# A change to a kernel

A Trainium2 kernel in Tile. Each change is traced through the code before it is run; then its result is given, and at the end why.

## The inputs

From the reference program:

~~~python
D_MODEL = 1024
BATCH = 1
SEQ = 1024
DEPTH = 2
DEC_BATCH = 8
DEC_SEQ = 16
PAST_LEN = 256
CHUNK = 64
N_A_LAYERS = max(1, DEPTH // 2)
N_B_LAYERS = DEPTH - N_A_LAYERS
HEAD_DIM = 64
FOX_HEADS = D_MODEL // HEAD_DIM
SWA_Q_HEADS = D_MODEL // HEAD_DIM
SWA_KV_HEADS = SWA_Q_HEADS // 4
SWA_GROUP = SWA_Q_HEADS // SWA_KV_HEADS
WINDOW = 128
WIN_CHUNKS = WINDOW // CHUNK
Q_BLOCK = 128
D_FF = -(-(8 * D_MODEL) // (3 * 256)) * 256
PLE_DIM = 256
EPS = 1e-6
SCALE = HEAD_DIM ** -0.5
kernel_name = 'yoco_fox_swa_sink_streaming_step'
_drawn_inputs = setup_inputs
def setup_inputs(seed: int = 0) -> dict:
    key = jax.random.key(seed)
    it = iter(jax.random.split(key, 40))
    f32 = jnp.float32
    D = D_MODEL
    def nrm(shape, scale=1.0):
        return jax.random.normal(next(it), shape, f32) * scale
    def gain(shape):
        return 1.0 + 0.02 * nrm(shape)
    swa_buf = min(WINDOW, PAST_LEN)
    return {
        'x_prompt': nrm((BATCH, SEQ, D)),
        'x_sample': nrm((DEC_BATCH, DEC_SEQ, D)),
        'cache_fox_k': nrm((N_A_LAYERS, DEC_BATCH, PAST_LEN, FOX_HEADS, HEAD_DIM)),
        'cache_fox_v': nrm((N_A_LAYERS, DEC_BATCH, PAST_LEN, FOX_HEADS, HEAD_DIM)),
        'cache_fox_logf': jax.nn.log_sigmoid(4.0 + nrm((N_A_LAYERS, DEC_BATCH, PAST_LEN, FOX_HEADS))),
        'cache_swa_k': nrm((DEC_BATCH, swa_buf, SWA_KV_HEADS, HEAD_DIM)),
        'cache_swa_v': nrm((DEC_BATCH, swa_buf, SWA_KV_HEADS, HEAD_DIM)),
        'p_prompt': nrm((DEPTH, BATCH, SEQ, PLE_DIM)),
        'p_sample': nrm((DEPTH, DEC_BATCH, DEC_SEQ, PLE_DIM)),
        'norm_mix_pre': gain((DEPTH, D)),
        'norm_mix_post': gain((DEPTH, D)),
        'norm_ffn_pre': gain((DEPTH, D)),
        'norm_ffn_post': gain((DEPTH, D)),
        'fox_w_in': nrm((N_A_LAYERS, D, 3 * FOX_HEADS * HEAD_DIM + FOX_HEADS), D ** -0.5),
        'fox_b_f': jnp.linspace(1.0, 6.0, FOX_HEADS, dtype=f32)[None, :] + 0.01 * nrm((N_A_LAYERS, FOX_HEADS)),
        'fox_w_out': nrm((N_A_LAYERS, FOX_HEADS * HEAD_DIM, D), (FOX_HEADS * HEAD_DIM) ** -0.5),
        'swa_w_q': nrm((N_B_LAYERS, D, SWA_Q_HEADS * HEAD_DIM), D ** -0.5),
        'swa_sinks': nrm((N_B_LAYERS, SWA_Q_HEADS), 0.5),
        'swa_w_out': nrm((N_B_LAYERS, SWA_Q_HEADS * HEAD_DIM, D), (SWA_Q_HEADS * HEAD_DIM) ** -0.5),
        'kv_norm': gain((D,)),
        'swa_w_kv': nrm((D, 2 * SWA_KV_HEADS * HEAD_DIM), D ** -0.5),
        'ffn_w_gate': nrm((DEPTH, D, D_FF), D ** -0.5),
        'ffn_w_up': nrm((DEPTH, D, D_FF), D ** -0.5),
        'ffn_w_down': nrm((DEPTH, D_FF, D), D_FF ** -0.5),
        'ple_norm': gain((DEPTH, D)),
        'ple_w_gate': nrm((DEPTH, D, D), D ** -0.5),
        'ple_b_gate': nrm((DEPTH, D), 0.02),
        'ple_w_proj': nrm((DEPTH, PLE_DIM, D), PLE_DIM ** -0.5),
    }
def setup_inputs(seed=0):
    import zlib
    import numpy as np
    out = dict(_drawn_inputs(seed))
    spreads = {}
    factors = {'norm_ffn_pre': 2.679,
     'norm_ffn_post': 3.822,
     'swa_sinks': 48.658,
     'kv_norm': 23.084,
     'ple_norm': 200.0,
     'ple_b_gate': 200.0}
    for name, (base, spread) in spreads.items():
        noise = np.random.default_rng([zlib.crc32(name.encode()), seed]).standard_normal(out[name].shape)
        drawn = base * np.exp(spread * noise) if base else spread * noise
        out[name] = __import__('jax').numpy.asarray(drawn.astype(out[name].dtype))
    for name, factor in factors.items():
        out[name] = (out[name] * factor).astype(out[name].dtype)
    return out
~~~

## The kernel

This version passes the check below. Parts that the changes do not touch are left out, as marked.

~~~python
from contextlib import ExitStack
import numpy as np
import concourse.bass as bass
import concourse.tile as tile
from concourse import mybir
from concourse._compat import with_exitstack
F32 = mybir.dt.float32
F32R = mybir.dt.float32r
I32 = mybir.dt.int32
AF = mybir.ActivationFunctionType
ALU = mybir.AluOpType
MULT, ADD, SUB, MIN = ALU.mult, ALU.add, ALU.subtract, ALU.min
P = 128
D = 1024
KT = 8
SEQ = 1024
T = 1152
C = 384
NC3 = 3
H = 16
HD = 64
NB = 8
FFT = 22
BIG = 1e30
EPS = 1e-6
# ... lines 26 to 31 stand in the diff
def tile_kernel(ctx: ExitStack, tc: tile.TileContext, i, o, upto=99):
    nc = tc.nc
# ... lines 34 to 50 stand in the diff
    pp_d = dr.tile([2, D, T], F32, name="pp_d")
    h_d = dr.tile([D, T], F32, name="h_d")
    q2_d = dr.tile([D, T], F32, name="q2_d")
# ... lines 54 to 61 stand in the diff
    def round_r(eng, out, in_):
        if eng == "a":
            nc.scalar.copy(out, in_)
        elif eng == "v":
            nc.vector.tensor_copy(out, in_)
        else:
            nc.gpsimd.tensor_scalar(out, in_, 1.0, 1.0, op0=MULT, op1=MULT)
# ... lines 69 to 76 stand in the diff
            n = src.shape[-1]
            raw = wp.tile([P, 1024], F32, name="wraw", tag="wraw", bufs=2)
            nc.sync.dma_start(raw[:, :n], src)
            if gain is not None:
                k0, nk = gain[1], gain[2]
# ... lines 82 to 89 stand in the diff
        def get(self, k):
            while len(self.done) < min(len(self.specs), k + 1 + self.ahead):
                self.load(len(self.done))
            return self.done[k]
    def units(ap, gain=None):
        return [(ap[u], None if gain is None else (gain[0], *gain[1](u))) for u in range(ap.shape[0])]
    def mm3(ps, w, a, first, last):
        nc.tensor.matmul(ps, w[0], a[0], start=first, stop=False)
        nc.tensor.matmul(ps, w[0], a[1], start=False, stop=False)
        nc.tensor.matmul(ps, w[1], a[0], start=False, stop=last)
    def feat(ps, unit, a, nk=KT):
        hi = unit[0].rearrange("p (k c) -> p k c", c=P)
        lo = unit[1].rearrange("p (k c) -> p k c", c=P)
        for k in range(nk):
            mm3(ps, (hi[:, k, :], lo[:, k, :]), (a[0][:, k, :], a[1][:, k, :]),
                k == 0, k == nk - 1)
    def stats(src):
        acc = tp.tile([P, C], F32, name="acc", tag="acc", bufs=1)
        for k in range(KT):
            if k == 0:
                nc.scalar.activation(acc, src[:, k, :], AF.Square)
                continue
            sq = tp.tile([P, C], F32, name="sq", tag="sq", bufs=2)
# ... lines 113 to 118 stand in the diff
                             start=True, stop=True)
        v = tp.tile([R3, P], F32, name="rv", tag="rv", bufs=2)
        t = tp.tile([R3, P], F32, name="rt", tag="rt", bufs=2)
        y = tp.tile([R3, P], F32, name="ry", tag="ry", bufs=2)
        nc.vector.tensor_scalar(v, ps[:R3, :P], 1.0 / D, EPS, op0=MULT, op1=ADD)
        nc.vector.tensor_scalar(t.bitcast(I32), v.bitcast(I32), 1, None, op0=ALU.logical_shift_right)
        nc.vector.tensor_scalar(y.bitcast(I32), t.bitcast(I32), -1.0, RSQRT_MAGIC, op0=MULT, op1=ADD)
        for _ in range(3):
# ... lines 127 to 132 stand in the diff
                             start=j == 0, stop=j == 2)
        r = tp.tile([P, C], F32, name="rr", tag="rr", bufs=2)
        nc.scalar.copy(r, pr[:, :C])
        return r
    def normed(src, r, g):
        hi, lo = act_slot(F32R, "ahi"), act_slot(F32R, "alo")
        for k in range(KT):
            tmp = tp.tile([P, C], F32, name="tmp", tag="tmp", bufs=2)
            if g is None:
                nc.vector.tensor_tensor(tmp, src[:, k, :], r, MULT)
            else:
                nc.vector.scalar_tensor_tensor(tmp, src[:, k, :], gains[:, g, k:k + 1], r, MULT, MULT)
            round_r("a", hi[:, k, :], tmp)
            low_part(lo[:, k, :], tmp, hi[:, k, :])
        return hi, lo
# ... lines 148 to 158 left out
    def fm(dram, c):
        return dram[:, c * C:(c + 1) * C].rearrange("(k p) t -> p k t", p=P)
    def residual(y, r, g, hsrc, c):
        hv = fm(hsrc, c)
        for k in range(KT):
            st = tp.tile([P, C], F32, name="st", tag="st", bufs=2)
# ... lines 165 to 179 stand in the diff
        xt = act_slot(F32, "x")
        for k in range(0, KT, 2):
            dmaq[(k // 2) % 2].dma_start(xt[:, k:k + 2, :], fm(xT, c)[:, k:k + 2, :])
        return xt
    def ple_project(l, pw, c):
        praw, w2 = pw
        cs = slice(c * C, (c + 1) * C)
        phl = tp.tile([P, 2, 2, C], F32R, name="phl", tag="phl")
        round_r("a", phl[:, 0], praw[:, :, cs])
        low_part(phl[:, 1], praw[:, :, cs], phl[:, 0])
        for f in range(KT):
            fs = slice(f * P, (f + 1) * P)
            ps = psmm.tile([P, 512], F32, name="ps", tag="mm")
            for k, w in enumerate(w2):
                mm3(ps[:, :C], (w[0][:, fs], w[1][:, fs]), (phl[:, 0, k], phl[:, 1, k]),
                    k == 0, k == 1)
# ... lines 196 to 213 stand in the diff
    Wv = Weights(units(i["w_va"]) + units(i["w_vb"]) + units(i["w_vc"]))
# ... lines 215 to 220 stand in the diff
            for k in range(KT):
                if us[k // 2] is None:
                    us[k // 2] = Wv.get(4 * piece + k // 2)
                hi, lo = us[k // 2]
                ws = slice((k % 2) * n, (k % 2 + 1) * n)
                nc.tensor.matmul(ps[:, :n], ahi[:, k, ts], hi[:, ws], start=k == 0, stop=False)
                nc.tensor.matmul(ps[:, :n], ahi[:, k, ts], lo[:, ws], start=False, stop=False)
                nc.tensor.matmul(ps[:, :n], alo[:, k, ts], hi[:, ws], start=False, stop=k == KT - 1)
            ev = tp.tile([P, C], F32, name="ev", tag="ev", bufs=4)
# ... lines 230 to 234 left out
        if piece == 0:
# ... lines 236 to 245 left out
            nc.vector.tensor_tensor(s_, s_, e_, MULT)
            nc.vector.tensor_tensor(t_, s_, s_, MULT)
            nc.vector.tensor_scalar(e_, t_, 2.0 / 17, None, op0=MULT)
            for n_ in (15, 13, 11, 9, 7, 5, 3):
                nc.vector.scalar_tensor_tensor(e_, e_, 2.0 / n_, t_, ADD, MULT)
# ... lines 251 to 256 stand in the diff
            for half in range(2):
                ps = psmm.tile([P, 512], F32, name="ps", tag="mm")
                lo_t, hi_t = half * 512, half * 512 + 512
                blks = [j for j in range(NB) if j * P < hi_t]
                for j in blks:
                    t0 = max(lo_t, j * P)
# ... lines 263 to 273 left out
            nc.vector.tensor_tensor(nlf, lf[:, 8, :].unsqueeze(1).to_broadcast([P, 8, H]),
                                    bd.unsqueeze(2).to_broadcast([P, 8, H]), MULT)
            ps = psmm.tile([P, 512], F32, name="ps", tag="mm")
            nc.tensor.matmul(ps[:, :272], clf[:, 0, :], tri[:, :272], start=True, stop=False)
            nc.tensor.matmul(ps[:, 128:272], clf[:, 1, :], tri[:, :144], start=False, stop=False)
            nc.tensor.matmul(ps[:, 256:272], nlf.rearrange("p b h -> p (b h)"), tri16, start=False, stop=True)
# ... lines 280 to 301 stand in the diff
    pT = ph.enter_context(tc.tile_pool(name="pT", bufs=2, space=PSUM))
    pV = ph.enter_context(tc.tile_pool(name="pV", bufs=1, space=PSUM))
    cmask = tp.tile([P, P], F32, name="cmask", tag="cmask")
    nc.sync.dma_start(cmask, i["cmask"])
    oc = [act_slot(F32, "oc") for _ in range(NC3)]
    def split_dup(src_rows, name):
        raw = wp.tile([P, SEQ], F32, name=name, tag="wraw", bufs=2)
# ... lines 309 to 340 left out
            kc = tp.tile([P, 4, 256], F32, name="kc", tag="kc", bufs=1)
            nc.sync.dma_start(kc, i["ckT"][b, g * 512:(g + 1) * 512, :].rearrange("(k p) t -> p k t", p=P))
            vc = tp.tile([P, 2, 512], F32, name="vc", tag="vc", bufs=1)
# ... lines 344 to 382 left out
    def prep(hp):
        aux = ap_.tile([P, 3, SEQ], F32, name="aux", tag="act")
        vp = aux[:, 2, :].rearrange("p (j c) -> p j c", c=P)
        nc.sync.dma_start(vp, v_o[:SEQ, hp * P:(hp + 1) * P].rearrange("(j p) c -> p j c", p=P))
        st, FB, FD = [], [], []
        for e in range(2):
            h = 2 * hp + e
            rows = slice(h * HD, (h + 1) * HD)
            s = ap_.tile([P, 3, SEQ], F32R, name="qk", tag="act")
            raw = split_dup(q_d[rows, :SEQ], "qraw")
            round_r("p", s[:, 0, :], raw)
            nc.vector.tensor_tensor(s[HD:, 0, :], raw[HD:, :], s[HD:, 0, :].bitcast(F32), SUB)
            raw = split_dup(kT_o[rows, :SEQ], "kraw")
            round_r("p", s[:, 1, :], raw)
            low_part(s[:, 2, :], raw, s[:, 1, :])
            st.append(s)
            fb = tp.tile([P, SEQ], F32, name="FB", tag="FB", bufs=4)
            nc.sync.dma_start(fb, f_d[h:h + 1, :].to_broadcast([P, SEQ]))
            fd = aux[:, e, :].rearrange("p (j k) -> p j k", k=P)
            nc.gpsimd.tensor_tensor(fd, fb.rearrange("p (j k) -> p j k", k=P),
                                    cmask.unsqueeze(1).to_broadcast([P, NB, P]), ADD)
# ... lines 404 to 410 stand in the diff
            nxt = prep(hp + 1)
        for m in range(4):
# ... lines 413 to 424 stand in the diff
                        ps = pS.tile([P, 512], F32, name="S", tag="S")
                        wm = max(w, 256)
                        for part in (1, 2):
                            nc.tensor.matmul(ps[:, :wm], s[:, 0, qb * P:(qb + 1) * P], s[:, part, k0:k0 + wm],
                                             start=part == 1, stop=part == 2)
                        last = k0 + w == nk
# ... lines 431 to 436 left out
                        for (c0, cw, bias) in pieces:
                            mo = tp.tile([P, 1], F32, name="mn", tag="mn", bufs=8)
# ... lines 439 to 448 left out
                        pt = pT.tile([P, 512], F32, name="pT", tag="T")
# ... lines 450 to 457 left out
            pv = pV.tile([P, 512], F32, name="pV", tag="V")
# ... lines 459 to 476 left out
    def layer_tail(l, oc):
        nonlocal tp, psmm, psst
        ph = ExitStack()
        tp = ph.enter_context(tc.tile_pool(name=f"tpt{l}", bufs=1))
        psmm = ph.enter_context(tc.tile_pool(name=f"mmt{l}", bufs=6, space=PSUM))
        psst = ph.enter_context(tc.tile_pool(name=f"stt{l}", bufs=2, space=PSUM))
        hprev = xT if l == 0 else h_d
        def split_o(c):
            hi, lo = act_slot(F32R, "ohi"), act_slot(F32R, "olo")
            for k in range(KT):
                round_r("a", hi[:, k, :], oc[c][:, k, :])
# ... lines 488 to 496 stand in the diff
        oa = [split_o(c) for c in range(NC3)]
        mix = [None] * NC3
        a = [None] * NC3
        def out_body(f, c, w, last):
            if mix[c] is None:
                mix[c] = act_slot(F32, "mix")
# ... lines 503 to 515 stand in the diff
                specs += [(i["w_gate"][l, f], None), (i["w_up"][l, f], None)]
            specs += [(i["w_down"][l, f], None) for f in (2 * g, 2 * g + 1)]
        W = Weights(specs, ahead=1)
        NG = FFT // 2
        y = [None] * NC3
        b = [None] * NC3
        for g in range(NG):
            u0 = 6 * g
# ... lines 524 to 534 stand in the diff
                hi = tp.tile([P, C], F32R, name="hhi", tag="hhi", bufs=6)
                lo = tp.tile([P, C], F32R, name="hlo", tag="hlo", bufs=6)
                with tc.high_priority(offset=HP):
                    nc.vector.tensor_tensor(hf, sil, pu[:, :C], MULT)
# ... lines 539 to 544 stand in the diff
                wd = [W.get(u0 + 4), W.get(u0 + 5)]
                for f in range(KT):
                    fs = slice(f * P, (f + 1) * P)
                    ps = psmm.tile([P, 512], F32, name="pd", tag="mm")
                    for fi in range(2):
                        mm3(ps[:, :C], (wd[fi][0][:, fs], wd[fi][1][:, fs]), hid[fi, c], fi == 0, fi == 1)
                    if g == 0:
                        nc.scalar.copy(y[c][:, f, :], ps[:, :C])
# ... lines 553 to 567 stand in the diff
                for fi, c in order:
                    gu(fi, c)
                for c in range(NC3):
                    down(c)
        def ple_body(f, c, w, last):
            fs, cs = slice(f * P, (f + 1) * P), slice(c * C, (c + 1) * C)
# ... lines 574 to 579 stand in the diff
            nc.vector.tensor_tensor(gt, gt, pp, MULT)
# ... lines 581 to 611 stand in the diff
            for e in range(2):
                kd = tp.tile([P, C], F32, name="kd", tag="hlo", bufs=6)
                er = slice(e * HD, (e + 1) * HD)
                nc.scalar.copy(kd[:HD, :], ps[er, :C])
                nc.vector.tensor_copy(kd[HD:, :], ps[er, :C])
                kv = 2 * u + e
                round_r("a", Ks[c][:, kv, 0, :], kd)
                low_part(Ks[c][:, kv, 1, :], kd, Ks[c][:, kv, 0, :])
        for blk in range(3):
            ts = slice(blk * P, (blk + 1) * P)
            ps = psmm.tile([P, 512], F32, name="ps", tag="mm")
            for k in range(KT):
                hi, lo = W.get(2 + k // 4)
                ws = slice((k % 4) * 256, (k % 4 + 1) * 256)
# ... lines 626 to 647 stand in the diff
    nc.vector.tensor_scalar(nsk, sk, -1.0, None, op0=MULT)
    skr = tp.tile([P, 2], F32, name="skr", tag="skr")
    nc.sync.dma_start(skr, i["sink_rows"])
    nskr = tp.tile([P, 2], F32, name="nskr", tag="nskr")
    nc.vector.tensor_scalar(nskr, skr, -1.0, None, op0=MULT)
    hm = tp.tile([P, P], F32, name="hm", tag="hm")
    nc.sync.dma_start(hm, i["hm"])
    sel = tp.tile([P, 64], F32, name="sel", tag="sel")
# ... lines 656 to 745 stand in the diff
        nc.vector.memset(z, 0.0)
# ... lines 747 to 753 stand in the diff
        nc.sync.dma_start(zf[:HD, :, 0:16], q2v[:HD, :, bt])
        nc.sync.dma_start(zf[HD:, :, 16:32], q2v[HD:, :, bt])
        kc = tp.tile([P, 2, 144], F32, name="kc", tag="kc", bufs=2)
        nc.sync.dma_start(kc[:, :, :128], i["sckT"][b].rearrange("(u p) t -> p u t", p=P))
        nc.sync.dma_start(kc[:, :, 128:], k2v[:, :, bt])
        vc = tp.tile([P, 256], F32, name="vc", tag="vc", bufs=2)
        nc.sync.dma_start(vc, i["scvf"][b])
        vn = tp.tile([16, 256], F32, name="vn", tag="vn", bufs=2)
        nc.sync.dma_start(vn, sv_o[SEQ + b * 16:SEQ + (b + 1) * 16, :])
# ... lines 763 to 773 stand in the diff
            pts = tp.tile([P, 256], F32, name="pts", tag="pts", bufs=2)
            nc.vector.tensor_copy(pts[:, :P], pt[:, :P])
            nc.scalar.copy(pts[:16, P:256], pt[:16, P:256])
            pv = pV.tile([P, 512], F32, name="sV", tag="V")
# ... lines 778 to 783 stand in the diff
            nc.sync.dma_start(fm(yT, c), oc[c])
        return
    ph, _ = layer_tail(1, oc)
    ph.close()
_OUTS = {
    "yT": (D, T), "kT": (D, T), "v": (T, D), "logf": (T, H), "skT": (256, T), "sv": (T, 256),
# ... lines 790 to 856 left out
    yT, kT, v, lf, skT, sv = (np.asarray(g[n]) for n in ("yT", "kT", "v", "logf", "skT", "sv"))
    y = yT.T
    k = kT.T
    sk = skT.T
# ... lines 861 to 884 left out
~~~

## The check

Each version is built for the chip and then run in the instruction-level simulator with its race detector on. The run must end, and the outputs must be finite and agree with the reference within bounds. A version can fail by a data race, a semaphore race, a deadlock, NaN or inf, wrong values, a read of memory that it has not written, or a refusal by the build. The simulator fills memory that was never written with NaN and refuses most reads of bytes that still belong to an earlier tile. Tile gives a tile its slot at its first write; tiles of one tag take their slots in the order in which the code first writes them, while other ready work may be reordered; a deadlock over slots is found when the kernel is built.

## Change 1, to the kernel above

~~~diff
--- before.py
+++ after.py
@@ -26,6 +26,12 @@
 RSQRT_MAGIC = float(0x5F3759DF)
 ROUND_MAGIC = 12582912.0
 HP = 1000
+def serpentine_order(keep):
+    rest = 8 - keep
+    loads = list(range(8)) + list(range(rest - 1, -1, -1)) + list(range(keep, 8))
+    back = [8 + rest - 1 - f if f < rest else f for f in range(8)]
+    third = [back[f] if f < keep else 8 + rest + f - keep for f in range(8)]
+    return loads, [list(range(8)), back, third]
 (G_MIX0, G_MIX1, G_POST0, G_POST1, G_FFN0, G_FFN1, G_FPOST0, G_FPOST1,
  G_PLE0, G_PLE1, G_KV, B_PLE0, B_PLE1) = range(13)
 @with_exitstack
@@ -34,17 +40,14 @@
     PSUM = bass.MemoryType.PSUM
     cp = ctx.enter_context(tc.tile_pool(name="cp", bufs=1))
     dr = ctx.enter_context(tc.tile_pool(name="dr", bufs=1, space=bass.MemoryType.DRAM))
-    wp = ctx.enter_context(tc.tile_pool(name="wp", bufs=6))
+    wp = ctx.enter_context(tc.tile_pool(name="wp", bufs=3))
     ap_ = ctx.enter_context(tc.tile_pool(name="ap", bufs=9))
     def const(name, shape):
         t = cp.tile(shape, F32, name=name, tag=name)
         nc.sync.dma_start(t, i[name])
         return t
-    gains = const("gains", [P, 13, KT])
-    ident = const("ident", [P, P])
     ones = cp.tile([P, P], F32, name="ones", tag="ones")
     nc.vector.memset(ones, 1.0)
-    row32 = const("row32", [P, 3, P])
     q_d = dr.tile([D, T], F32, name="q_d")
     f_d = dr.tile([H, SEQ], F32, name="f_d")
     fs_d = dr.tile([P, 272], F32, name="fs_d")
@@ -54,8 +57,6 @@
     xT, yT = i["xT"], o["yT"]
     kT_o, v_o, logf_o = o["kT"], o["v"], o["logf"]
     skT_o, sv_o = o["skT"], o["sv"]
-    nc.sync.dma_start(o["sck"], i["swa_ck"])
-    nc.sync.dma_start(o["scv"], i["swa_cv"])
     dmaq = [nc.sync, nc.scalar]
     def act_slot(dt, name):
         return ap_.tile([P, KT, C], dt, name=name, tag="act")
@@ -69,8 +70,8 @@
     def low_part(out, x, hi):
         nc.vector.tensor_tensor(out, x, hi.bitcast(F32), SUB)
     class Weights:
-        def __init__(self, specs, eng="a", ahead=2, gain=None):
-            self.specs, self.eng, self.ahead, self.gain = specs, eng, ahead, gain
+        def __init__(self, specs, eng="a", ahead=2, sets=2):
+            self.specs, self.eng, self.ahead, self.sets = specs, eng, ahead, sets
             self.done = []
         def load(self, k):
             src, gain = self.specs[k]
@@ -82,8 +83,9 @@
                 r3 = raw[:, :n].rearrange("p (k c) -> p k c", k=nk)
                 g = gains[:, gain[0], k0:k0 + nk].unsqueeze(2).to_broadcast([P, nk, n // nk])
                 nc.vector.tensor_tensor(r3, r3, g, MULT)
-            hi = wp.tile([P, 1024], F32R, name="whi", tag="whi")
-            lo = wp.tile([P, 1024], F32R, name="wlo", tag="wlo")
+            t = k % self.sets
+            hi = wp.tile([P, 1024], F32R, name="whi", tag=f"whi{t}")
+            lo = wp.tile([P, 1024], F32R, name="wlo", tag=f"wlo{t}")
             round_r(self.eng, hi[:, :n], raw[:, :n])
             low_part(lo[:, :n], raw[:, :n], hi[:, :n])
             self.done.append((hi, lo))
@@ -113,6 +115,7 @@
             nc.scalar.activation(sq, src[:, k, :], AF.Square)
             nc.vector.tensor_tensor(acc, acc, sq, ADD)
         R3 = 3 * 32
+        yield
         ps = psst.tile([P, 512], F32, name="pstat", tag="st")
         for j in range(3):
             nc.tensor.matmul(ps[32 * j:32 * j + 32, :P], ones[:, :32], acc[:, j * P:(j + 1) * P],
@@ -127,6 +130,7 @@
             nc.vector.tensor_tensor(t, y, y, MULT)
             nc.vector.scalar_tensor_tensor(t, t, -0.5, v, MULT, MULT)
             nc.vector.scalar_tensor_tensor(y, t, 1.5, y, ADD, MULT)
+        yield
         pr = psst.tile([P, 512], F32, name="prms", tag="st")
         for j in range(3):
             nc.tensor.matmul(pr[:, j * P:(j + 1) * P], row32[:R3, j, :], y,
@@ -165,15 +169,30 @@
             nc.sync.dma_start(st, hv[:, k, :])
             nc.vector.scalar_tensor_tensor(y[:, k, :], y[:, k, :], gains[:, g, k:k + 1], r, MULT, MULT)
             nc.vector.tensor_tensor(y[:, k, :], y[:, k, :], st, ADD)
+    class Chains:
+        def __init__(self):
+            self.live = []
+        def add(self, gen):
+            next(gen)
+            self.live.append(gen)
+        def tick(self):
+            for gen in list(self.live):
+                if next(gen, gen) is gen:
+                    self.live.remove(gen)
+        def until(self, ready):
+            while not ready():
+                self.tick()
+    chains = Chains()
     ph = ExitStack()
     tp = ph.enter_context(tc.tile_pool(name="tp1", bufs=1))
     psmm = ph.enter_context(tc.tile_pool(name="mm1", bufs=6, space=PSUM))
     psst = ph.enter_context(tc.tile_pool(name="st1", bufs=2, space=PSUM))
+    def p_load(l, praw, c):
+        cs = slice(c * C, (c + 1) * C)
+        nc.sync.dma_start(praw[:, :, cs], i["pT"][l][:, cs].rearrange("(k p) t -> p k t", p=P))
     def ple_load(l):
         praw = ap_.tile([P, 2, T], F32, name="praw", tag="act")
-        for c in range(NC3):
-            cs = slice(c * C, (c + 1) * C)
-            nc.sync.dma_start(praw[:, :, cs], i["pT"][l][:, cs].rearrange("(k p) t -> p k t", p=P))
+        p_load(l, praw, 0)
         W = Weights(units(i["w_pp"][l]), ahead=0)
         return praw, (W.get(0), W.get(1))
     def x_load(c):
@@ -196,18 +215,34 @@
             ev = tp.tile([P, C], F32, name="ev", tag="ev", bufs=4)
             nc.scalar.copy(ev, ps[:, :C])
             nc.sync.dma_start(pp_d[l][fs, cs], ev)
+            if f % 3 == 2:
+                with tc.high_priority(offset=HP):
+                    chains.tick()
     a = [None] * NC3
     pw = ple_load(0)
-    x0 = [x_load(c) for c in range(NC3)]
+    x0 = [x_load(0)]
+    gains = const("gains", [P, 13, KT])
+    row32 = const("row32", [P, 3, P])
+    p_load(0, pw[0], 1)
+    p_load(0, pw[0], 2)
+    x0 += [x_load(1), x_load(2)]
+    ident = const("ident", [P, P])
+    def first_norm(c):
+        r = yield from stats(x0[c])
+        a[c] = normed(x0[c], r, G_MIX0)
+    with tc.high_priority(offset=HP):
+        chains.add(first_norm(0))
     ple_project(0, pw, 0)
-    a[0] = normed(x0[0], stats(x0[0]), G_MIX0)
     ple_project(0, pw, 1)
+    chains.add(first_norm(1))
     ple_project(0, pw, 2)
-    a[1] = normed(x0[1], stats(x0[1]), G_MIX0)
     pw = ple_load(1)
-    for c in range(NC3):
+    p_load(1, pw[0], 1)
+    p_load(1, pw[0], 2)
+    ple_project(1, pw, 0)
+    chains.add(first_norm(2))
+    for c in range(1, NC3):
         ple_project(1, pw, c)
-    a[2] = normed(x0[2], stats(x0[2]), G_MIX0)
     bf = tp.tile([P, H], F32, name="bf", tag="bf")
     nc.sync.dma_start(bf, i["b_f"].to_broadcast([P, H]))
     lf = tp.tile([P, 9, H], F32, name="lf", tag="lf")
@@ -215,6 +250,7 @@
     for piece, (n, col) in enumerate(((272, 0), (384, 256), (384, 640))):
         us = [Wv.get(4 * piece + u) if u < 3 else None for u in range(4)]
         for blk in range(9):
+            chains.until(lambda: a[blk // 3] is not None)
             ahi, alo = a[blk // 3]
             ts = slice((blk % 3) * P, (blk % 3 + 1) * P)
             ps = psmm.tile([P, 512], F32, name="ps", tag="mm")
@@ -251,6 +287,7 @@
             nc.vector.scalar_tensor_tensor(e_, e_, 2.0, s_, ADD, MULT)
             nc.vector.tensor_tensor(lf, m_, e_, SUB)
             nc.sync.dma_start(logf_o.rearrange("(b p) h -> p b h", p=P), lf)
+        if piece == 1:
             tri = tp.tile([P, 1024], F32, name="tri", tag="tri")
             nc.sync.dma_start(tri, i["tri"])
             fsb = tp.tile([H, SEQ], F32, name="fsb", tag="fsb")
@@ -280,22 +317,7 @@
             fs = tp.tile([P, 272], F32, name="fs", tag="fs")
             nc.scalar.copy(fs, ps[:, :272])
             nc.sync.dma_start(fs_d, fs)
-    Wqk = Weights(units(i["w_qk"]))
-    for u in range(16):
-        for c in range(NC3):
-            ps = psmm.tile([P, 512], F32, name="ps", tag="mm")
-            feat(ps[:, :C], Wqk.get(u), a[c])
-            ev = tp.tile([P, C], F32, name="ev", tag="ev", bufs=4)
-            rows = slice((u // 2) * P, (u // 2 + 1) * P)
-            if u % 2 == 0:
-                nc.scalar.copy(ev, ps[:, :C])
-                nc.sync.dma_start(kT_o[rows, c * C:(c + 1) * C], ev)
-            else:
-                nc.scalar.activation(ev, ps[:, :C], AF.Copy, scale=-(HD ** -0.5))
-                nc.sync.dma_start(q_d[rows, c * C:(c + 1) * C], ev)
     ph.close()
-    if upto < 1:
-        return
     ph = ExitStack()
     tp = ph.enter_context(tc.tile_pool(name="tp2", bufs=1))
     pS = ph.enter_context(tc.tile_pool(name="pS", bufs=5, space=PSUM))
@@ -404,7 +426,24 @@
             FB.append(fb)
             FD.append(fd)
         return vp, st, FB, FD
-    nxt = prep(0)
+    Wqk = Weights(units(i["w_qk"]))
+    for u in range(16):
+        if u == 15:
+            nxt = prep(0)
+        for c in range(NC3):
+            ps = pS.tile([P, 512], F32, name="ps", tag="S")
+            feat(ps[:, :C], Wqk.get(u), a[c])
+            ev = tp.tile([P, C], F32, name="ev", tag="kc" if (3 * u + c) % 2 else "vc", bufs=1)
+            rows = slice((u // 2) * P, (u // 2 + 1) * P)
+            if u % 2 == 0:
+                nc.scalar.copy(ev, ps[:, :C])
+                nc.sync.dma_start(kT_o[rows, c * C:(c + 1) * C], ev)
+            else:
+                nc.scalar.activation(ev, ps[:, :C], AF.Copy, scale=-(HD ** -0.5))
+                nc.sync.dma_start(q_d[rows, c * C:(c + 1) * C], ev)
+    if upto < 1:
+        ph.close()
+        return
     for hp in range(8):
         vp, st, FB, FD = nxt
         if hp < 7:
@@ -413,12 +452,12 @@
             PT = []
             for e in range(2):
                 s = st[e]
-                pt_sb = [wp.tile([P, 4, 256], F32, name="PT", tag="wlo") for _ in range(1 + m // 2)]
+                pt_sb = [wp.tile([P, 4, 256], F32, name="PT", tag=f"wlo{e}") for _ in range(1 + m // 2)]
                 PT.append(pt_sb)
                 for qi in range(2):
                     qb = 2 * m + qi
                     nk = (qb + 1) * P
-                    tt = wp.tile([P, SEQ], F32, name="tt", tag="whi")
+                    tt = wp.tile([P, SEQ], F32, name="tt", tag=f"whi{qi}")
                     mn = None
                     for k0 in range(0, nk, 512):
                         w = min(512, nk - k0)
@@ -488,9 +527,8 @@
                 low_part(lo[:, k, :], oc[c][:, k, :], hi[:, k, :])
             return hi, lo
         def serpentine(ws, body):
-            order = list(range(KT)) + [1, 0] + [6, 7]
-            W = Weights([(ws[f], None) for f in order], ahead=1)
-            at = [list(range(KT)), [9, 8] + list(range(2, KT)), [9, 8, 2, 3, 4, 5, 10, 11]]
+            loads, at = serpentine_order(6)
+            W = Weights([(ws[f], None) for f in loads], ahead=1)
             for c in range(NC3):
                 for f in (range(KT) if c != 1 else reversed(range(KT))):
                     body(f, c, W.get(at[c][f]), (f == KT - 1) if c != 1 else (f == 0))
@@ -503,13 +541,24 @@
             ps = psmm.tile([P, 512], F32, name="ps", tag="mm")
             feat(ps[:, :C], w, oa[c])
             nc.scalar.copy(mix[c][:, f, :], ps[:, :C])
+            chains.tick()
             if last:
-                r = stats(mix[c])
-                residual(mix[c], r, G_POST0 + l, hprev, c)
-                nc.sync.dma_start(fm(h_d, c), mix[c])
-                r = stats(mix[c])
-                a[c] = normed(mix[c], r, G_FFN0 + l)
+                chains.add(after_mix(c))
+        def after_mix(c):
+            r = yield from stats(mix[c])
+            residual(mix[c], r, G_POST0 + l, hprev, c)
+            nc.sync.dma_start(fm(h_d, c), mix[c])
+            r = yield from stats(mix[c])
+            a[c] = normed(mix[c], r, G_FFN0 + l)
+        def after_ffn(c):
+            r = yield from stats(y[c])
+            residual(y[c], r, G_FPOST0 + l, h_d, c)
+            r = yield from stats(y[c])
+            b[c] = normed(y[c], r, G_PLE0 + l)
         serpentine(i["w_out"][l], out_body)
+        if l == 0:
+            nc.sync.dma_start(o["sck"], i["swa_ck"])
+            nc.sync.dma_start(o["scv"], i["swa_cv"])
         specs = []
         for g in range(FFT // 2):
             for f in (2 * g, 2 * g + 1):
@@ -524,11 +573,13 @@
             hid = {}
             def gu(fi, c):
                 wg, wu = W.get(u0 + 2 * fi), W.get(u0 + 2 * fi + 1)
+                chains.until(lambda: a[c] is not None)
                 pg = psmm.tile([P, 512], F32, name="pg", tag="mm")
                 feat(pg[:, :C], wg, a[c])
                 sil = tp.tile([P, C], F32, name="sil", tag="sil", bufs=2)
                 with tc.high_priority(offset=HP):
                     nc.scalar.activation(sil, pg[:, :C], AF.Silu)
+                chains.tick()
                 pu = psmm.tile([P, 512], F32, name="pu", tag="mm")
                 feat(pu[:, :C], wu, a[c])
                 hf = tp.tile([P, C], F32, name="hf", tag="hf", bufs=2)
@@ -539,6 +590,7 @@
                     round_r("a", hi, hf)
                     low_part(lo, hf, hi)
                 hid[fi, c] = (hi, lo)
+                chains.tick()
             def down(c):
                 if g == 0:
                     y[c] = act_slot(F32, "y")
@@ -553,15 +605,14 @@
                     else:
                         with tc.high_priority(offset=HP):
                             nc.vector.tensor_tensor(y[c][:, f, :], y[c][:, f, :], ps[:, :C], ADD)
+                    if f % 4 == 3:
+                        chains.tick()
             if g == NG - 1:
                 for c in range(NC3):
                     gu(0, c)
                     gu(1, c)
                     down(c)
-                    r = stats(y[c])
-                    residual(y[c], r, G_FPOST0 + l, h_d, c)
-                    r = stats(y[c])
-                    b[c] = normed(y[c], r, G_PLE0 + l)
+                    chains.add(after_ffn(c))
             else:
                 order = [(fi, c) for c in range(NC3) for fi in range(2)] if g == 0 else \
                         [(fi, c) for fi in range(2) for c in range(NC3)]
@@ -574,6 +625,7 @@
             pp = tp.tile([P, C], F32, name="pp", tag="hhi", bufs=6)
             nc.sync.dma_start(pp, pp_d[l][fs, cs])
             ps = psmm.tile([P, 512], F32, name="ps", tag="mm")
+            chains.until(lambda: b[c] is not None)
             feat(ps[:, :C], w, b[c])
             gt = tp.tile([P, C], F32, name="gt", tag="hlo", bufs=6)
             nc.scalar.activation(gt, ps[:, :C], AF.Sigmoid, bias=gains[:, B_PLE0 + l, f:f + 1])
@@ -581,31 +633,30 @@
             nc.vector.tensor_tensor(y[c][:, f, :], y[c][:, f, :], gt, ADD)
             if l == 1:
                 nc.sync.dma_start(yT[fs, cs], y[c][:, f, :])
-            elif last:
+            chains.tick()
+            if l == 0 and last:
                 nc.sync.dma_start(fm(h_d, c), y[c])
-                if upto >= 4:
-                    r = stats(y[c])
-                    a2.append(normed(y[c], r, None))
-        a2 = []
+                chains.add(after_ple(c))
+        def after_ple(c):
+            r = yield from stats(y[c])
+            a2[c] = normed(y[c], r, None)
+        a2 = [None] * NC3
         serpentine(i["w_pg"][l], ple_body)
         return ph, a2
     ph, a = layer_tail(0, oc)
-    if upto < 4:
-        ph.close()
-        for c in range(NC3):
-            t = act_slot(F32, "dbg")
-            nc.sync.dma_start(t, fm(h_d, c))
-            nc.sync.dma_start(fm(yT, c), t)
-        return
+    q_loads, q_at = serpentine_order(3)
+    w_q = units(i["w_q2"], (G_MIX1, lambda u: (0, 8)))
     spec = units(i["w_k2"], (G_KV, lambda u: (0, 8))) + units(i["w_v2"], (G_KV, lambda u: (4 * u, 4))) \
-        + units(i["w_q2"], (G_MIX1, lambda u: (0, 8)))
-    W = Weights(spec, ahead=2)
+        + [w_q[u] for u in q_loads]
+    W = Weights(spec, ahead=2, sets=1)
     Ks = [ap_.tile([P, 4, 2, C], F32R, name="Ks", tag="act") for _ in range(NC3)]
     for c in range(NC3):
         cs = slice(c * C, (c + 1) * C)
         for u in range(2):
+            chains.until(lambda: a[c] is not None)
             ps = psmm.tile([P, 512], F32, name="ps", tag="mm")
             feat(ps[:, :C], W.get(u), a[c])
+            chains.tick()
             ev = tp.tile([P, C], F32, name="ev", tag="hhi", bufs=6)
             nc.scalar.copy(ev, ps[:, :C])
             nc.sync.dma_start(skT_o[u * P:(u + 1) * P, cs], ev)
@@ -626,22 +677,16 @@
                 nc.tensor.matmul(ps[:, :256], a[c][0][:, k, ts], hi[:, ws], start=k == 0, stop=False)
                 nc.tensor.matmul(ps[:, :256], a[c][0][:, k, ts], lo[:, ws], start=False, stop=False)
                 nc.tensor.matmul(ps[:, :256], a[c][1][:, k, ts], hi[:, ws], start=False, stop=k == KT - 1)
+            chains.tick()
             ev = tp.tile([P, C], F32, name="ev", tag="hhi", bufs=6)
             nc.scalar.copy(ev[:, :256], ps[:, :256])
             nc.sync.dma_start(sv_o[c * C + blk * P:c * C + (blk + 1) * P, :], ev[:, :256])
-    for u in range(KT):
-        for c in range(NC3):
-            ps = psmm.tile([P, 512], F32, name="ps", tag="mm")
-            feat(ps[:, :C], W.get(4 + u), a[c])
-            ev = tp.tile([P, C], F32, name="ev", tag="hhi", bufs=6)
-            nc.scalar.activation(ev, ps[:, :C], AF.Copy, scale=-(HD ** -0.5))
-            nc.sync.dma_start(q2_d[u * P:(u + 1) * P, c * C:(c + 1) * C], ev)
     ph.close()
     ph = ExitStack()
     tp = ph.enter_context(tc.tile_pool(name="tp8", bufs=1))
-    pS = ph.enter_context(tc.tile_pool(name="pS8", bufs=4, space=PSUM))
+    pS = ph.enter_context(tc.tile_pool(name="pS8", bufs=5, space=PSUM))
     pT = ph.enter_context(tc.tile_pool(name="pT8", bufs=2, space=PSUM))
-    pV = ph.enter_context(tc.tile_pool(name="pV8", bufs=2, space=PSUM))
+    pV = ph.enter_context(tc.tile_pool(name="pV8", bufs=1, space=PSUM))
     sk = tp.tile([P, H], F32, name="sk", tag="sk")
     nc.sync.dma_start(sk, i["sinks"].to_broadcast([P, H]))
     nsk = tp.tile([P, H], F32, name="nsk", tag="nsk")
@@ -656,90 +701,25 @@
     nc.sync.dma_start(sel, i["sel"])
     sab = tp.tile([P, 2, 144], F32, name="sab", tag="sab")
     nc.sync.dma_start(sab, i["sab"].rearrange("u p k -> p u k"))
-    Vs = ap_.tile([P, NB, 256], F32, name="Vs", tag="act")
-    nc.sync.dma_start(Vs, sv_o[:SEQ, :].rearrange("(j p) c -> p j c", p=P))
-    oc = [act_slot(F32, "oc") for _ in range(NC3)]
-    def softmax_sink(tt, w, mn, sink_col):
-        l = tp.tile([P, 1], F32, name="l", tag="l", bufs=6)
-        es = tp.tile([P, 1], F32, name="es", tag="es", bufs=6)
-        nc.scalar.activation(tt, tt, AF.Exp, bias=mn, scale=-1.0, accum_out=l)
-        nc.scalar.activation(es, sink_col, AF.Exp, bias=mn, scale=1.0)
+    oc = [None] * NC3
+    Vs = [None] * NC3
+    def load_v(c):
+        if Vs[c] is None:
+            Vs[c] = tp.tile([P, 3, 256], F32, name="Vs", tag="Vs", bufs=3)
+            nc.sync.dma_start(Vs[c], sv_o[c * C:(c + 1) * C, :].rearrange("(j p) c -> p j c", p=P))
+    def queries(npass, c):
+        for u in (range(KT) if npass != 1 else reversed(range(KT))):
+            ps = pS.tile([P, 512], F32, name="ps", tag="S")
+            feat(ps[:, :C], W.get(4 + q_at[npass][u]), a[c])
+            ev = tp.tile([P, C], F32, name="ev", tag="ev", bufs=2)
+            nc.scalar.activation(ev, ps[:, :C], AF.Copy, scale=-(HD ** -0.5))
+            nc.sync.dma_start(q2_d[u * P:(u + 1) * P, c * C:(c + 1) * C], ev)
+    def sink_norm(l, mn, sink, w):
+        es = tp.tile([P, w], F32, name="es", tag="es", bufs=4)
+        nc.vector.tensor_tensor(es, sink, mn, ADD)
+        nc.scalar.activation(es, es, AF.Exp)
         nc.vector.tensor_tensor(l, l, es, ADD)
         nc.vector.reciprocal(l, l)
-        return l
-    for c in range(NC3):
-        blocks = [n for n in range(3 * c, 3 * c + 3) if n < NB]
-        for u in range(2):
-            Qs = ap_.tile([P, 8, C], F32R, name="Qs", tag="act")
-            AB = []
-            for e in range(2):
-                ab = tp.tile([P, 4, 256], F32, name="ab", tag="ab", bufs=2)
-                nc.sync.dma_start(ab, i["ab"][2 * u + e].rearrange("g p k -> p g k"))
-                AB.append(ab)
-                for g0 in range(0, 4, 2):
-                    raw = wp.tile([P, 2, C], F32, name="q2raw", tag="wraw", bufs=2)
-                    qv = q2_d[u * 512 + g0 * P:u * 512 + (g0 + 2) * P, c * C:(c + 1) * C].rearrange(
-                        "(g p) t -> p g t", p=P)[e * HD:(e + 1) * HD]
-                    nc.sync.dma_start(raw[:HD], qv)
-                    nc.sync.dma_start(raw[HD:], qv)
-                    qs = Qs[:, e * 4 + g0:e * 4 + g0 + 2, :]
-                    round_r("p", qs, raw)
-                    nc.vector.tensor_tensor(qs[HD:], raw[HD:], qs[HD:].bitcast(F32), SUB)
-            for n in blocks:
-                nw = P if n == 0 else 256
-                PT = []
-                qo = (n % 3) * P
-                for e in range(2):
-                    kv = 2 * u + e
-                    pt_sb = tp.tile([P, 2, 512], F32, name="PT", tag="PT", bufs=3)
-                    PT.append(pt_sb)
-                    for g in range(4):
-                        hd = 4 * kv + g
-                        lq = Qs[:, e * 4 + g, qo:qo + P]
-                        ps = pS.tile([P, 512], F32, name="S", tag="S")
-                        tt = tp.tile([P, 256], F32, name="tt", tag="tt", bufs=4)
-                        if n % 3 == 0:
-                            segs = [(0, Ks[c], 0, 0)] if n == 0 else \
-                                [(0, Ks[c - 1], P, P), (256, Ks[c], 0, 0)]
-                        else:
-                            segs = [(0, Ks[c], qo - P, 0)]
-                        for (p0, kt, k0, _) in segs:
-                            for part in range(2):
-                                nc.tensor.matmul(ps[:, p0:p0 + 256], lq, kt[:, kv, part, k0:k0 + 256],
-                                                 start=part == 0 and p0 == 0,
-                                                 stop=part == 1 and p0 == segs[-1][0])
-                        if n == 0:
-                            cols = [(0, P, 0, P)]
-                        elif n % 3 == 0:
-                            cols = [(P, P, 0, 0), (256, P, P, P)]
-                        else:
-                            cols = [(0, 256, 0, 0)]
-                        mn = nsk[:, hd:hd + 1]
-                        for (p0, w, t0, a0) in cols:
-                            mo = tp.tile([P, 1], F32, name="mn", tag="mn", bufs=8)
-                            nc.vector.tensor_tensor_reduce(
-                                out=tt[:, t0:t0 + w], in0=ps[:, p0:p0 + w], in1=AB[e][:, g, a0:a0 + w],
-                                scale=1.0, scalar=mn, op0=ADD, op1=MIN, accum_out=mo)
-                            mn = mo
-                        l = softmax_sink(tt[:, :nw], nw, mn, sk[:, hd:hd + 1])
-                        nc.gpsimd.tensor_scalar(tt[:, :nw], tt[:, :nw], l, 1.0, op0=MULT, op1=MULT)
-                        pt = pT.tile([P, 512], F32, name="pT", tag="T")
-                        for j in range(nw // P):
-                            nc.tensor.transpose(pt[:, j * P:(j + 1) * P], tt[:, j * P:(j + 1) * P], ident)
-                        dst = pt_sb[:, :nw // P, g * P:(g + 1) * P]
-                        src = pt[:, :nw].rearrange("p (j q) -> p j q", q=P)
-                        if g % 2:
-                            nc.vector.tensor_copy(dst, src)
-                        else:
-                            nc.scalar.copy(dst, src)
-                pv = pV.tile([P, 512], F32, name="pV", tag="V")
-                nj = nw // P
-                for j in range(nj):
-                    for e in range(2):
-                        kv = 2 * u + e
-                        nc.tensor.matmul(pv[e * HD:(e + 1) * HD, :], Vs[:, n - nj + 1 + j, kv * HD:(kv + 1) * HD],
-                                         PT[e][:, j, :], start=j == 0, stop=j == nj - 1)
-                nc.scalar.copy(oc[c][:, u * 4:u * 4 + 4, qo:qo + P], pv.rearrange("p (g q) -> p g q", q=P))
     qz = []
     for n_ in range(2):
         z = tp.tile([P, 2, 4, 32], F32, name=f"qz{n_}", tag=f"qz{n_}")
@@ -747,7 +727,7 @@
         qz.append(z)
     q2v = q2_d[:, SEQ:T].rearrange("(k p) t -> p k t", p=P)
     k2v = skT_o[:, SEQ:T].rearrange("(u p) t -> p u t", p=P)
-    for b in range(8):
+    def swa_sample(b):
         z = qz[b % 2]
         bt = slice(b * 16, (b + 1) * 16)
         zf = z.rearrange("p u g t -> p (u g) t")
@@ -763,11 +743,13 @@
         for u in range(2):
             ps = pS.tile([P, 512], F32, name="sS", tag="S")
             nc.tensor.matmul(ps[:, :144], z[:, u].rearrange("p g t -> p (g t)"), kc[:, u, :], start=True, stop=True)
-            mn = tp.tile([P, 1], F32, name="mn", tag="mn", bufs=8)
-            tt = tp.tile([P, 256], F32, name="tt", tag="tt", bufs=4)
+            mn = tp.tile([P, 1], F32, name="mns", tag="mns", bufs=4)
+            tt = tp.tile([P, 144], F32, name="tts", tag="tts", bufs=3)
             nc.vector.tensor_tensor_reduce(out=tt[:, :144], in0=ps[:, :144], in1=sab[:, u, :], scale=1.0,
                                            scalar=nskr[:, u:u + 1], op0=ADD, op1=MIN, accum_out=mn)
-            l = softmax_sink(tt[:, :144], 144, mn, skr[:, u:u + 1])
+            l = tp.tile([P, 1], F32, name="ls", tag="ls", bufs=4)
+            nc.scalar.activation(tt[:, :144], tt[:, :144], AF.Exp, bias=mn, scale=-1.0, accum_out=l)
+            sink_norm(l, mn, skr[:, u:u + 1], 1)
             pt = pT.tile([P, 512], F32, name="sT", tag="T")
             nc.tensor.transpose(pt[:, :P], tt[:, :P], ident)
             nc.tensor.transpose(pt[:16, P:256], tt[:, P:144], ident)
@@ -778,6 +760,95 @@
             nc.tensor.matmul(pv[:, :P], pts[:, :P], vc[:, u * P:(u + 1) * P], start=True, stop=False)
             nc.tensor.matmul(pv[:, :P], pts[:16, P:256], vn[:, u * P:(u + 1) * P], start=False, stop=True)
             heads_out(pv[:, :P], l, oc[2][:, u * 4:u * 4 + 4, 256 + b * 16:256 + (b + 1) * 16])
+    def swa(c, u):
+        load_v(max(c - 1, 0))
+        load_v(c)
+        if oc[c] is None:
+            oc[c] = act_slot(F32, "oc")
+        blocks = [n for n in range(3 * c, 3 * c + 3) if n < NB]
+        Qs = ap_.tile([P, 8, C], F32R, name="Qs", tag="act")
+        AB = []
+        for e in range(2):
+            ab = tp.tile([P, 4, 256], F32, name="ab", tag="ab", bufs=2)
+            nc.sync.dma_start(ab, i["ab"][2 * u + e].rearrange("g p k -> p g k"))
+            AB.append(ab)
+            for g0 in range(0, 4, 2):
+                raw = wp.tile([P, 2, C], F32, name="q2raw", tag="wraw", bufs=2)
+                qv = q2_d[u * 512 + g0 * P:u * 512 + (g0 + 2) * P, c * C:(c + 1) * C].rearrange(
+                    "(g p) t -> p g t", p=P)[e * HD:(e + 1) * HD]
+                nc.sync.dma_start(raw[:HD], qv)
+                nc.sync.dma_start(raw[HD:], qv)
+                qs = Qs[:, e * 4 + g0:e * 4 + g0 + 2, :]
+                round_r("p", qs, raw)
+                nc.vector.tensor_tensor(qs[HD:], raw[HD:], qs[HD:].bitcast(F32), SUB)
+        for n in blocks:
+            nw = P if n == 0 else 256
+            PT = []
+            qo = (n % 3) * P
+            for e in range(2):
+                kv = 2 * u + e
+                pt_sb = wp.tile([P, 2, 512], F32, name="PT", tag="wlo1")
+                PT.append(pt_sb)
+                tt = wp.tile([P, 4, 256], F32, name="tt", tag="whi1")
+                mn = tp.tile([P, 4], F32, name="mn", tag="mn", bufs=6)
+                l = tp.tile([P, 4], F32, name="l", tag="l", bufs=6)
+                if n % 3:
+                    segs, cols = [(0, Ks[c], qo - P)], [(0, 256, 0)]
+                elif n == 0:
+                    segs, cols = [(0, Ks[c], 0)], [(0, P, P)]
+                else:
+                    segs, cols = [(0, Ks[c - 1], P), (256, Ks[c], 0)], [(P, P, 0), (256, P, P)]
+                for g in range(4):
+                    lq = Qs[:, e * 4 + g, qo:qo + P]
+                    ps = pS.tile([P, 512], F32, name="S", tag="S")
+                    for (p0, kt, k0) in segs:
+                        for part in range(2):
+                            nc.tensor.matmul(ps[:, p0:p0 + 256], lq, kt[:, kv, part, k0:k0 + 256],
+                                             start=part == 0 and p0 == 0,
+                                             stop=part == 1 and p0 == segs[-1][0])
+                    m_in = nsk[:, 4 * kv + g:4 * kv + g + 1]
+                    t0 = 0
+                    for (p0, w, a0) in cols:
+                        last = p0 == cols[-1][0]
+                        m_out = mn[:, g:g + 1] if last else tp.tile([P, 1], F32, name="mp", tag="mp", bufs=4)
+                        nc.vector.tensor_tensor_reduce(
+                            out=tt[:, g, t0:t0 + w], in0=ps[:, p0:p0 + w], in1=AB[e][:, g, a0:a0 + w],
+                            scale=1.0, scalar=m_in, op0=ADD, op1=MIN, accum_out=m_out)
+                        m_in = m_out
+                        t0 += w
+                    nc.scalar.activation(tt[:, g, :nw], tt[:, g, :nw], AF.Exp, bias=mn[:, g:g + 1], scale=-1.0,
+                                         accum_out=l[:, g:g + 1])
+                sink_norm(l, mn, sk[:, 4 * kv:4 * kv + 4], 4)
+                for g in range(4):
+                    nc.gpsimd.tensor_scalar(tt[:, g, :nw], tt[:, g, :nw], l[:, g:g + 1], 1.0, op0=MULT, op1=MULT)
+                for j in range(nw // P):
+                    pt = pT.tile([P, 512], F32, name="pT", tag="T")
+                    for g in range(4):
+                        nc.tensor.transpose(pt[:, g * P:(g + 1) * P], tt[:, g, j * P:(j + 1) * P], ident)
+                    if j:
+                        nc.vector.tensor_copy(pt_sb[:, j, :], pt)
+                    else:
+                        nc.scalar.copy(pt_sb[:, j, :], pt)
+            pv = pV.tile([P, 512], F32, name="pV", tag="V")
+            nj = nw // P
+            for j in range(nj):
+                kb = n - nj + 1 + j
+                for e in range(2):
+                    kv = 2 * u + e
+                    nc.tensor.matmul(pv[e * HD:(e + 1) * HD, :], Vs[kb // 3][:, kb % 3, kv * HD:(kv + 1) * HD],
+                                     PT[e][:, j, :], start=j == 0, stop=j == nj - 1)
+            nc.scalar.copy(oc[c][:, u * 4:u * 4 + 4, qo:qo + P], pv.rearrange("p (g q) -> p g q", q=P))
+            done[0] += 1
+            if done[0] % 2 == 0:
+                swa_sample(done[0] // 2 - 1)
+    done = [0]
+    order = (2, 0, 1)
+    queries(0, order[0])
+    for npass, c in enumerate(order):
+        if npass < 2:
+            queries(npass + 1, order[npass + 1])
+        for u in ((0, 1) if npass != 1 else (1, 0)):
+            swa(c, u)
     ph.close()
     if upto < 6:
         for c in range(NC3):
~~~

### Trace

1. Hunks in order.
 - `serpentine_order` is new.
 - `wp` goes from 6 to 3 slots per tag, and the weight tags become `whi{t}`/`wlo{t}` with `t = k % self.sets`. `wraw` keeps 2.
 - `gains`, `row32` and `ident` are loaded later, and the `sck`/`scv` copies move.
 - `stats` becomes a generator with two yields; `Chains` drives it.
 - The first-layer norms become chains, and the K/Q projection moves into the second phase (tags `S`, `kc`, `vc`).
 - `PT` and `tt` in attention move to `wlo{e}`/`whi{qi}`.
 - `layer_tail` norms become chains.
 - Layer 2: `sets=1`, q weights in serpentine order, pools 5/2/1, and `queries`, `swa`, `swa_sample` interleaved.

2. Late constants. `gains` and `row32` are first used in the second and third stages of `first_norm(0)`, which run on ticks inside `ple_project(0, pw, 0)`. Both `const` calls precede that call. The first `Weights` use has gain None. Closed.

3. Chains in phase 1. `chains.add` runs the squares. Ticks at f=2 and f=5 run the rsqrt and then `normed`, so `a[0]` exists after one `ple_project`. `a[1]` completes in `ple_project(0, pw, 2)` and `a[2]` in `ple_project(1, pw, 1)`. `next(gen, gen) is gen` removes the finished generator. Could `until` spin forever? Each `until` follows an `add` for that index, so it ends.

4. Slots of `act` (9). At the moved projection, `a` holds 6 slots. `prep(0)` at u=15 first-writes `aux` and two `qk`: 9 in all. `x0` and `praw` are finished by then, and `oc` has no slot before its first write. `prep(0)` reads rows 0..127 of `q_d` and `kT_o`, written at u=0 and u=1. `Wqk.get(13)` has already loaded unit 15, so the `wraw` tiles of `prep(0)` do not sit in front of a needed weight. The omitted lines 309 to 382 are not judged. `ev` at 1536 bytes fits the 4096-byte `kc`/`vc` slots.

5. `serpentine_order(6)`: rest=2, loads 0..7,1,0,6,7; back = [9,8,2..7]; third = [9,8,2,3,4,5,10,11]. These match the removed lists. With two sets of three, entry 8 (even) takes the slot of entry 6 after pass 1 reads it, and entry 9 that of entry 7. Entry 10 waits for entry 8, read at third f=1; entry 11 waits for entry 9, read at third f=0. No other user of `wraw` lies between, and the matmuls that release the slots need nothing from entries 10 or 11. This closes.

6. FFN weights: six per group, three per set (0,2,4 and 1,3,5). In the last group all six are held and no further load of that `W` exists. Fits.

7. `act` in `layer_tail`: `oa` 6 plus `mix` 3. `a[0]` is written by the chain after pass 0 has finished with `oa[0]`. `y` follows the `mix` releases, `b[c]` follows `a[c]`, and `a2[c]` follows `b[c]`. The `chains.tick()` calls of the K/V loop complete `a2[2]` before `ph.close()`.

8. Layer 2 weights: `sets=1`, so every unit uses `whi0`/`wlo0` with 3 slots. There are 2+2+18=22 specs, `ahead=2`. `serpentine_order(3)`: rest=5, loads 0..7,4,3,2,1,0,3..7; back[f]=12-f for f<5; third = [12,11,10,13..17]. With the offset of 4, pass 1 reads entries 11,10,9,12,13,14,15,16 and pass 2 reads 16,15,14,17..21. The mapping is right.

9. Pass 0 trips: `get(11)` loads up to entry 13. Entries 12 and 13 wait for slots of 11, 10 or 9, freed by pass 1 at u=7,6,5. `queries(1, 0)` is emitted directly after `queries(0, 2)`, needs no `wraw`, and its `S` tiles precede any `swa` tile. So 12 and 13 proceed.

10. End of pass 1: `get(15)` runs `while len(self.done) < min(22, 18)`, loading entry 17; `get(16)` runs to 19, loading entry 18. The three `whi0` slots then hold entries 14, 15 and 16, all read again in pass 2 (u=2,1,0). So `hi` of entry 17 has no slot until `feat(ps[:, :C], W.get(4 + q_at[npass][u]), a[c])` of pass 2, u=0 has run. Meanwhile `nc.sync.dma_start(raw[:, :n], src)` has first-written `raw` of 17 and 18, the two slots of `wraw`. Each stays held until its `round_r` and `low_part`, which need the missing slot.

11. What comes between in code order? With `order = (2, 0, 1)`, npass 0 emits `queries(1, 0)` and then `swa(2, 0)` and `swa(2, 1)`; only npass 1 emits `queries(2, 1)`. `swa(2, 0)` opens `raw = wp.tile([P, 2, C], F32, name="q2raw", tag="wraw", bufs=2)`. That is the third `wraw` tile and must wait for entry 17's raw.

12. Could the scheduler run pass 2's matmuls early to break this? Their inputs `a[1]` and entry 16 are ready. Their output is `ps = pS.tile([P, 512], F32, name="ps", tag="S")`, the tag also used by `swa`'s scores and by `sS`. First writes in a tag follow code order, so pass 2's `ps` comes after the scores of `swa(2, 0)`. Those need `lq = Qs[...]`, made from `q2raw`. Five `S` banks do not help, since the order itself blocks. The ring is: q2raw → raw 17 → `whi0` slot of 16 → pass 2 matmul → `S` order → score matmul → Qs → q2raw. No edge depends on timing.

13. Remaining places. `sink_norm` computes exp(sink+mn), as before. `cols` keeps the old offsets. Blocks number 4+6+6=16, so `swa_sample` covers 0..7, and its `q2_d` columns come from `queries(0, 2)`. `Vs[kb // 3][:, kb % 3]` is loaded by the two `load_v` calls. `act` in layer 2 has the two slots of `a[2]` free for `Qs` and `oc[2]`. No value fault shows.

14. Forecast: the only finding is the slot cycle of step 12, certain on every schedule under the first-write order and met while the kernel is built, ahead of any numeric check. The expected outcome is a deadlock over `wraw`, `whi0` and `S`.

Verdict before the run: it deadlocks (chance of passing: 6 in 100).

### Result

The version deadlocked.

~~~text
DeadlockException: Deadlock detected!
Tile whi_16825 (needed by I-16827, InstTensorCopy from kernel.py::65) is waiting for a slot of tag 'whi0' of pool 'wp' (bufs=3); all of that tag's slots are held by whi_16747, whi_16754, whi_16761.
Tile wraw_16926 (needed by I-16927, InstDMACopy from kernel.py::80) is waiting for a slot of tag 'wraw' (without tag= or offset=, a tile's tag is its name) of pool 'wp' (bufs=2); all of that tag's slots are held by wraw_16822, wraw_16907.
Tile ps_17108 (needed by I-17109, InstMatmult from kernel.py::677) is waiting for a slot of tag 'mm' of pool 'mmt0' (bufs=6); all of that tag's slots are held by ps_16906, ps_16948, ps_16976, ps_17004, ps_17042, ps_17080.
If the tiles on a line above must be live at the same time, raise bufs= for their tag or give some of them another tag.
  line 952, in kernel: with tile.TileContext(nc) as tc:
~~~

## Trying a fix

The K/V loop reads entries 0 to 3 again for each `c`, so four units are live, but `sets=1` gives `whi0` only three slots. Entries 0, 1 and 2 hold them (`whi_16747`, `whi_16754`, `whi_16761`); `whi_16825` is entry 3. Its raw, `wraw_16822`, and entry 4's, `wraw_16907`, fill `wraw`; entry 5's `wraw_16926` waits. The first V block, `ps_16906`, needs entry 3, and six unfinished `mm` tiles block `ps_17108`. `sets=1` in change 1 set this off. K/V needs four units at once: both sets are free there, while `swa` later needs `whi1`/`wlo1`. So only the q weights keep one set. Steps 10 to 12 found another cycle, cured by `ahead=0` for q: entries 17 and 18 are then not loaded before `swa(2, 0)`.

~~~diff
--- before.py
+++ after.py
@@ -647,7 +647,7 @@
     q_loads, q_at = serpentine_order(3)
     w_q = units(i["w_q2"], (G_MIX1, lambda u: (0, 8)))
-    spec = units(i["w_k2"], (G_KV, lambda u: (0, 8))) + units(i["w_v2"], (G_KV, lambda u: (4 * u, 4))) \
-        + [w_q[u] for u in q_loads]
-    W = Weights(spec, ahead=2, sets=1)
+    spec = units(i["w_k2"], (G_KV, lambda u: (0, 8))) + units(i["w_v2"], (G_KV, lambda u: (4 * u, 4)))
+    W = Weights(spec, ahead=2)
+    Wq = Weights([w_q[u] for u in q_loads], ahead=0, sets=1)
     Ks = [ap_.tile([P, 4, 2, C], F32R, name="Ks", tag="act") for _ in range(NC3)]
     for c in range(NC3):
@@ -711,5 +711,5 @@
         for u in (range(KT) if npass != 1 else reversed(range(KT))):
             ps = pS.tile([P, 512], F32, name="ps", tag="S")
-            feat(ps[:, :C], W.get(4 + q_at[npass][u]), a[c])
+            feat(ps[:, :C], Wq.get(q_at[npass][u]), a[c])
             ev = tp.tile([P, C], F32, name="ev", tag="ev", bufs=2)
             nc.scalar.activation(ev, ps[:, :C], AF.Copy, scale=-(HD ** -0.5))
~~~

K/V entries take two slots in each set, within three. Each q load is emitted only when an earlier reader in code order has released a slot: own entries 5, 6, 7 before 8, and 10, 11, 12 stay for pass 2 with no raw pending. Code order is thus a valid schedule for `wraw`, `whi0` and `S`. No buffer grows. The risk is a fault hidden behind the deadlock, most likely in `heads_out` with one `pV` bank, whose lines are left out. Chance of passing: 77 in 100.

The patched version passed the check.

The run confirms that the two edits together build and pass, though not on a chip. The patch cures the fault: four live units have six slots, and no q raw waits across `swa(2, 0)`. Given up are the single K/V set and the explicit lookahead of the q loads. The need for `ahead=0` is unproven. The risk named in `heads_out` guessed at left-out lines; the pass shows no fault there.

## Why change 1 failed

The deciding rule is that tiles of one tag are first written in code order, which the check states. Entries 0 to 2 give up no slot before their last reads, at c=2, and the `mm` tiles of those reads come after `ps_17108`. The six tiles before it hold every bank: the V blocks wait for entry 3, and the `ev` tiles that would empty the c=1 K tiles come after those of the c=0 V blocks in the tag `hhi`. So no reordering frees a slot. Before the change, `wp` had `bufs=6` under a single tag: four K/V units and two ahead fitted.

On a chip. The build stops while the instructions are being ordered, so no program exists and nothing reaches a chip.

The trace in hindsight. The outcome was reached by a wrong cause: step 12's ring lies in `queries` and `swa`, but the build stopped in the K/V loop. Step 8 counted 3 slots and did not set them against the units re-read for each c.

False: step 2, "first used in the second and third stages": `row32` and `gains` are both first read after the second yield. Step 9, "needs no `wraw`": pass 1's `get(12)` to `get(16)` load entries 14 to 18 through `wraw`. Step 14, "the only finding", missed the K/V ring, and its "`S`" is wrong: the message names `mm` of pool `mmt0`.

The second ring of steps 10 to 12 recounts correctly, but no run showed it by itself. Step 4 left unprinted lines unjudged.

To carry over. When a change splits or shrinks the weight tags, count for every loop the units that each iteration re-reads, and compare that with the slots of the tag, before looking at prefetch distance.
